# A change to a kernel

A Trainium2 kernel in Tile. Each change is traced through the code before it is run; then its result is given, and at the end why.

## The inputs

From the reference program:

~~~python
D_MODEL = 1024
BATCH = 1
SEQ = 512
DEPTH = 2
N_META = 16
CHUNK = 64
SUB = 16
RET_HEADS = 4
RET_DK = 128
RET_DV = 128
GLA_HEADS = 4
GLA_DK = 64
GLA_DV = 128
GLA_GATE_RANK = 16
GLA_TAU = 16.0
D_FF = 2816
CONV_W = 3
ROPE_BASE = 10000.0
EPS = 1e-6
RET_QK = RET_HEADS * RET_DK
RET_V = RET_HEADS * RET_DV
GLA_QK = GLA_HEADS * GLA_DK
GLA_V = GLA_HEADS * GLA_DV
D_MIX = RET_V + GLA_V
IN_SPLITS = (RET_QK, RET_QK, RET_V, RET_V, GLA_QK, GLA_QK, GLA_V, GLA_V, GLA_GATE_RANK)
IN_WIDTH = 2 * RET_QK + 2 * RET_V + 2 * GLA_QK + 2 * GLA_V + GLA_GATE_RANK
kernel_name = "hybrid_retention_gla_convffn"
_drawn_inputs = setup_inputs
def setup_inputs(seed: int = 0) -> dict:
    key = jax.random.key(seed)
    ks = jax.random.split(key, 18)
    nrm = lambda k, shape, s: jax.random.normal(k, shape, jnp.float32) * s
    gain = lambda k, shape: 1.0 + 0.02 * jax.random.normal(k, shape, jnp.float32)
    return {
        "x": nrm(ks[0], (BATCH, SEQ, D_MODEL), 1.0),
        "meta_tokens": nrm(ks[1], (N_META, D_MODEL), 1.0),
        "pre_mix_norm": gain(ks[2], (DEPTH, D_MODEL)),
        "w_in": nrm(ks[3], (DEPTH, D_MODEL, IN_WIDTH), D_MODEL ** -0.5),
        "gla_gate_w2": nrm(ks[4], (DEPTH, GLA_GATE_RANK, GLA_QK), GLA_GATE_RANK ** -0.5),
        "gla_gate_b": nrm(ks[5], (DEPTH, GLA_QK), 0.1),
        "ret_norm_w": gain(ks[6], (DEPTH, RET_V)),
        "gla_norm_w": gain(ks[7], (DEPTH, GLA_V)),
        "w_out": nrm(ks[8], (DEPTH, D_MIX, D_MODEL), D_MIX ** -0.5),
        "post_mix_norm": gain(ks[9], (DEPTH, D_MODEL)),
        "pre_ffn_norm": gain(ks[10], (DEPTH, D_MODEL)),
        "ffn_up": nrm(ks[11], (DEPTH, D_MODEL, 2 * D_FF), D_MODEL ** -0.5),
        "ffn_conv_w": nrm(ks[12], (DEPTH, CONV_W, 2 * D_FF), CONV_W ** -0.5),
        "ffn_conv_b": nrm(ks[13], (DEPTH, 2 * D_FF), 0.02),
        "ffn_down": nrm(ks[14], (DEPTH, D_FF, D_MODEL), D_FF ** -0.5),
        "post_ffn_norm": gain(ks[15], (DEPTH, D_MODEL)),
    }
def setup_inputs(seed=0):
    import zlib
    import numpy as np
    out = dict(_drawn_inputs(seed))
    spreads = {}
    factors = {'ret_norm_w': 2.885, 'gla_norm_w': 3.08, 'post_ffn_norm': 2.822}
    for name, (base, spread) in spreads.items():
        noise = np.random.default_rng([zlib.crc32(name.encode()), seed]).standard_normal(out[name].shape)
        drawn = base * np.exp(spread * noise) if base else spread * noise
        out[name] = __import__('jax').numpy.asarray(drawn.astype(out[name].dtype))
    for name, factor in factors.items():
        out[name] = (out[name] * factor).astype(out[name].dtype)
    return out
~~~

## The kernel

This version passes the check below. Parts that the changes do not touch are left out, as marked.

~~~python
import math
from contextlib import ExitStack
import concourse.bass as bass
import concourse.tile as tile
from concourse import mybir
from concourse._compat import with_exitstack
F16 = mybir.dt.float16
F32 = mybir.dt.float32
U8 = mybir.dt.uint8
AF = mybir.ActivationFunctionType
ALU = mybir.AluOpType
P = 128
NMETA = 16
SEQ = 512
L = NMETA + SEQ
D = 1024
KD = D // P
DEPTH = 2
INW = 3600
DFF = 2816
KF = DFF // P
NH = 4
EPS = 1e-6
TAU = 16.0
ROPE_BASE = 10000.0
CHUNKS = [(0, 128), (128, 128), (256, 128), (384, 128), (512, 16)]
SPLIT = 256
LEVELS = [1, 2, 4, 8, 16, 32, 64]
WX = [400, 272, 144, 16]
SX = 8.0
SW = 128.0
SA = 8.0
# ... lines 33 to 80 stand in the diff
        for _ in range(n):
            i = 0
            while i < len(self.bg):
                try:
                    if next(self.bg[i]) is None:
                        break
# ... lines 87 to 92 stand in the diff
    def g(self, shape, dt=F32, name="g"):
        return self.gen.tile(shape, dt, tag="g", name=name)
    def sm(self, shape, name, dt=F32, bufs=None):
        return self.small.tile(shape, dt, tag=name, name=name, **({"bufs": bufs} if bufs else {}))
    def mm(self, shape, name="mm"):
        return self.pmm.tile(shape, F32, tag="mm", name=name)
    def mx(self, shape, name="mx"):
        return self.pmx.tile(shape, F32, tag="mx", name=name)
# ... lines 101 to 131 stand in the diff
        self.sinT = c.tile([P, L], F32, name="sinT")
        self.dtab = c.tile([P, NH, L], F32, name="dtab")
        self.mask = c.tile([P, len(LEVELS), 64], U8, name="mask")
# ... lines 135 to 143 stand in the diff
        r = self.sm([P, 8], "rs_r")
        nc.vector.tensor_scalar(out=t[:w, :n], in0=ss, scalar1=scale, scalar2=eps, op0=ALU.mult, op1=ALU.add)
        nc.gpsimd.tensor_tensor(out=r[:w, :n], in0=t[:w, :n], in1=self.mhalf[:w, :n], op=ALU.pow)
        return r
# ... lines 148 to 154 stand in the diff
        w = n // nk
        st = self.mx([P, 8], "nst")
# ... lines 157 to 168 stand in the diff
            nc.scalar.activation(acc[:, :n], src, AF.Square)
        else:
            sq = self.sm([P, 272], "sq", bufs=3)
# ... lines 172 to 181 stand in the diff
            nc.vector.scalar_tensor_tensor(out=t[:, :n], in0=m[k][:, n0:n1], scalar=self.par[:, rpost + k : rpost + k + 1],
# ... lines 183 to 241 stand in the diff
            for k in range(KD):
                if k % 4 == 0:
                    yield
# ... lines 245 to 251 stand in the diff
        self.blocks, self.key = [], {}
# ... lines 253 to 290 stand in the diff
        self.product(ps, [(u, k) for k in range(KD)], self.xh, n0, n1, m=m)
        evac(ps[:m, : n1 - n0], n0, n1)
    def vt_evac(self, vt):
        return lambda ps, n0, n1: self.nc.scalar.activation(vt[:, n0:n1], ps, AF.Copy, scale=IXW)
    def v_natural(self, vt):
        nc = self.nc
        vn = self.g([P, 4, P], F32, "vn")
        vnt = self.sm([16, P], "vnt", bufs=6)
        pt = self.mx([P, 4, P], "ptv")
        pt2 = self.mx([P, P], "ptv2")
        for j in range(4):
            nc.tensor.transpose(pt[:, j, :], vt[:, j * P : (j + 1) * P], self.ident)
        nc.tensor.transpose(pt2[:16, :], vt[:, 512:528], self.ident)
        nc.scalar.activation(vn, pt, AF.Copy)
        nc.scalar.activation(vnt, pt2[:16, :], AF.Copy)
        return lambda j: vn[:, j, :] if j < 4 else vnt
    def head_out(self, blocks, vn, wcol, gate, slot, ret):
        nc = self.nc
        o = self.mx([P, 4, P], "o")
        o2 = self.mx([P, P], "o2")
        for i in range(5):
            wi = CHUNKS[i][1]
            dst = o[:, i, :] if i < 4 else o2[:wi, :]
            for j in range(i + 1):
                wj = CHUNKS[j][1]
                nc.tensor.matmul(dst, blocks(j, i)[:wj], vn(j), start=j == 0, stop=j == i)
        yield
        mv = self.sm([P, 5, 2], "mv")
        nc.gpsimd.memset(mv[:, 4, :], 1.0)
        for i in range(5):
            wi = CHUNKS[i][1]
            src = o[:, i, :] if i < 4 else o2[:wi, :]
            st = self.sm([P, 6], "bst", bufs=8)
            nc.vector.bn_stats(out=st[:wi], in_=src)
            nc.vector.bn_aggr(out=mv[:wi, i, :], in_=st[:wi])
        if ret:
            r = self.rstd(mv[:, :, 1], 5, 1.0, EPS)
        else:
            q = self.sm([P, 5], "ms")
            nc.vector.tensor_tensor(out=q, in0=mv[:, :, 0], in1=mv[:, :, 0], op=ALU.mult)
            nc.vector.tensor_tensor(out=q, in0=q, in1=mv[:, :, 1], op=ALU.add)
            r = self.rstd(q, 5, 1.0, EPS * 64.0)
        yield
        on = self.g([P, 4, P], F32, "on")
        ont = self.sm([16, P], "ont", bufs=8)
        onv = lambda i: on[:, i, :] if i < 4 else ont
        for i in range(5):
            wi = CHUNKS[i][1]
            src = o[:, i, :] if i < 4 else o2[:wi, :]
            if ret:
                nc.vector.tensor_scalar(out=onv(i), in0=src, scalar1=mv[:wi, i, 0:1], scalar2=r[:wi, i : i + 1],
                                        op0=ALU.subtract, op1=ALU.mult)
            else:
                nc.vector.tensor_scalar(out=onv(i), in0=src, scalar1=r[:wi, i : i + 1], scalar2=None, op0=ALU.mult)
        while gate[0] is None:
            yield "waits"
        merged = self.merged[slot] = self.g([P, 2, L], F16, "merged")
        for t0, t1, n0, n1 in [(0, 2, 0, SPLIT), (2, 5, SPLIT, L)]:
            yield
            pt = self.mx([P, 272], "pto")
            for t in range(t0, t1):
                c0, w = CHUNKS[t]
                nc.tensor.transpose(pt[:, c0 - n0 : c0 - n0 + w], onv(t), self.ident[:w, :w])
            t = self.sm([P, 272], "tmp")
            n = n1 - n0
            nc.vector.scalar_tensor_tensor(out=t[:, :n], in0=pt[:, :n], scalar=self.par[:, wcol : wcol + 1], in1=gate[0][:, n0:n1],
                                           op0=ALU.mult, op1=ALU.mult)
            self.split(merged, t[:, :n], n0, n1)
    def rope(self, ps, dst, n0, n1):
        nc = self.nc
        n = n1 - n0
        b = self.sm([P, 272], "tmp")
        nc.vector.tensor_tensor(out=dst[:, n0:n1], in0=ps, in1=self.cosT[:, n0:n1], op=ALU.mult)
        nc.vector.tensor_tensor(out=b[0:64, :n], in0=ps[64:128], in1=self.sinT[64:128, n0:n1], op=ALU.mult)
        nc.vector.tensor_tensor(out=b[64:128, :n], in0=ps[0:64], in1=self.sinT[0:64, n0:n1], op=ALU.mult)
        nc.gpsimd.tensor_tensor(out=dst[:, n0:n1], in0=dst[:, n0:n1], in1=b[:, :n], op=ALU.add)
    def ret_scores(self, hd, kT, qT, res):
        nc = self.nc
        pa, pb, pc = self.g([P, L], F32, "pa"), self.g([P, 400], F32, "pb"), self.g([P, 432], F32, "pc")
        tiles = [pa, pb, pc[:, 0:272], pc[:, 272:416], pc[:, 416:432]]
        for j in range(5):
            c0, w = CHUNKS[j]
# ... lines 373 to 379 left out
    def gla_decay(self, l, gaT, pr, res):
        nc = self.nc
        col = R_GB + 2 * l + pr
# ... lines 383 to 385 left out
        for n0, n1 in ((0, SPLIT), (SPLIT, L)):
# ... lines 387 to 392 left out
        nc.scalar.activation(e, e, AF.Exp, scale=-1.0)
# ... lines 394 to 397 left out
        nc.scalar.activation(a, nb, AF.Exp, scale=0.25 / TAU)
# ... lines 399 to 401 left out
    def gla_scores(self, kq, a, res):
# ... lines 403 to 419 left out
        tot, toff = a, 0
        for li, lv in enumerate(LEVELS):
# ... lines 422 to 426 left out
            p0, b0, t0, l0 = [list(d) for d in k0.ap]
            both = bass.AP(tensor=k0.tensor, offset=k0.offset, ap=[p0, b0, [L + lv, 2], l0])
            nc.scalar.activation(v(x[:, 0]), both, AF.Copy)
            nc.vector.tensor_tensor(out=v(x[:, 1]), in0=both, in1=v(x[:, 0]), op=ALU.subtract)
            t2 = tot[:, : n // lv].rearrange("p (b two) -> p b two", two=2)
            nc.gpsimd.tensor_tensor(out=k0[:, :, 0, :], in0=k0[:, :, 0, :], in1=t2[:, :, 1:2].to_broadcast([P, nb, lv]), op=ALU.mult)
            q1 = v(qT[:, :n])[:, :, 1, :]
            nc.vector.tensor_tensor(out=q1, in0=q1, in1=t2[:, :, 0:1].to_broadcast([P, nb, lv]), op=ALU.mult)
            tn = tots[:, toff : toff + nb]
            toff += nb
            nc.vector.tensor_tensor(out=tn, in0=t2[:, :, 0], in1=t2[:, :, 1], op=ALU.mult)
            tot = tn
            for h in range(2):
                pb = self.mx([P, 512], "lps")
                ps, pst = pb[:, :256].rearrange("p (c t) -> p c t", c=4), pb[:16, 256:264]
                hs = slice(64 * h, 64 * h + 64)
                for c in range(5 if lv <= 8 else 4):
                    c0, w = CHUNKS[c]
                    keys = [x[hs, i, c0 : c0 + w] for i in range(2)]
                    qs = [v(x[hs, i, c0 : c0 + w])[:, :, 1, :] for i in range(2)]
# ... lines 447 to 452 left out
                else:
                    o4 = dg[h].rearrange("p c (b two l) -> p c b two l", two=2, l=lv)[:, :, :, 1, :]
                    m4 = self.mask[:, li, None, :].rearrange("p o (b l) -> p o b l", l=lv).to_broadcast([P, 4, 64 // lv, lv])
                    nc.vector.copy_predicated(o4, m4, ps.rearrange("p c (b l) -> p c b l", l=lv))
                if lv <= 8:
                    o4 = dt[:, h].rearrange("p (b two l) -> p b two l", two=2, l=lv)[:, :, 1, :]
                    m4 = self.mask[:16, li, :8].rearrange("p (b l) -> p b l", l=lv)
                    nc.vector.copy_predicated(o4, m4, pst.rearrange("p (b l) -> p b l", l=lv))
            yield
        kx = self.g([P, 2, 512], F16, "kx")
        self.split(kx, kT[:, :512], 0, 512)
        yield
# ... lines 465 to 469 left out
        for j in (2, 1, 0):
            nc.vector.tensor_scalar(out=qx[j][:, P:], in0=qx[j + 1], scalar1=tot[:, j + 1 : j + 2], scalar2=None, op0=ALU.mult)
        qha, qhb = self.g([P, 2, 400], F16, "qha"), self.g([P, 2, 432], F16, "qhb")
# ... lines 473 to 475 left out
        yield
        xs = []
        for h in range(2):
            hs = slice(64 * h, 64 * h + 64)
            row = []
            for j in range(4):
                ps = self.mx([P, 400], "xps")
# ... lines 483 to 488 left out
                if j < 2:
                    xt = self.g([P, 400 if j == 0 else 432], F32, "xsc")
                t = xt[:, :wj] if j < 2 else xt[:, 272:416] if j == 2 else xt[:, 416:432]
                nc.scalar.activation(t, ps[:, :wj], AF.Copy)
                row.append(t)
            xs.append(row)
            yield
        def blocks(h):
            def f(j, i):
                if i == j:
                    return dg[h][:, j, :] if j < 4 else dt[:, h, :]
                b = P * (i - j - 1)
                return xs[h][j][:, b : b + CHUNKS[i][1]]
            return f
        res["sc"] = [blocks(0), blocks(1)]
    def mixer(self, l):
        nc = self.nc
        self.merged = [None] * KD
# ... lines 507 to 516 stand in the diff
                    out[nm, h] = self.g([16, L] if nm == "ga" else [P, L], F32, nm)
                t = out[nm, h]
                if nm in ("rk", "rq"):
                    self.rope(ps, t, n0, n1)
                else:
                    nc.scalar.activation(t[:, n0:n1], ps, AF.Silu if nm in gates_n else AF.Copy, scale=IXW)
            return f
        gates_n = ("gr", "rg")
        kq = [self.gen.tile([P, 2, L], F32, tag="kq", name="kq", bufs=2) for _ in range(2)]
        for pr in range(2):
            out["gk", pr], out["gq", pr] = kq[pr][:, 0, :], kq[pr][:, 1, :]
        def gla(pr):
            res = {}
            yield from self.gla_decay(l, out["ga", 0], pr, res)
            yield from self.gla_scores(kq[pr], res["a"], res)
            for h in range(2):
                hd = 2 * pr + h
                while ("gv", hd) not in vnat:
                    yield "waits"
                yield from self.head_out(res["sc"][h], vnat["gv", hd], R_GLA + 4 * l + hd, gates["gr", hd], 4 + hd, False)
        def ret(hd):
            res = {}
            yield from self.ret_scores(hd, out["rk", hd], out["rq", hd], res)
            while ("rv", hd) not in vnat:
                yield "waits"
            yield from self.head_out(res["sc"], vnat["rv", hd], R_RET + 4 * l + hd, gates["rg", hd], hd, True)
        def vtr(key):
            vnat[key] = self.v_natural(out[key])
            yield
        def done(nm, h):
            if (nm, h) == ("gq", 1):
                self.spawn(gla(0))
                self.spawn(gla(1))
            elif nm in ("gv", "rv"):
                self.bg.insert(0, vtr((nm, h)))
            elif nm == "rq":
# ... lines 553 to 566 stand in the diff
    def out_proj(self, l):
        nc = self.nc
# ... lines 569 to 585 stand in the diff
        lo = 0 if l < DEPTH - 1 else NMETA
        av = []
        us = {}
        def conv(u, c, col):
            ci = lambda i: 88 + (l * 3 + i) * 44 + col
            nc.vector.tensor_scalar(out=c[:, lo:L], in0=u[:, 2 + lo : 2 + L], scalar1=self.cvec[:, ci(2) : ci(2) + 1],
                                    scalar2=self.cvec[:, l * 44 + col : l * 44 + col + 1], op0=ALU.mult, op1=ALU.add)
# ... lines 593 to 634 stand in the diff
        m = [self.g([P, L], F32, "m") for _ in range(KD)]
# ... lines 636 to 656 stand in the diff
        for i in range(2):
# ... lines 658 to 691 stand in the diff
        final(1)
        part(1, (2,))
        final(2)
        part(1, (3,))
        final(3)
    def run(self):
# ... lines 698 to 713 stand in the diff
    Kern(ctx, tc, a).run()
_INS = ["x", "meta_tokens", "pre_mix_norm", "w_in", "gla_gate_w2", "gla_gate_b", "ret_norm_w", "gla_norm_w", "w_out",
        "post_mix_norm", "pre_ffn_norm", "ffn_up", "ffn_conv_w", "ffn_conv_b", "ffn_down", "post_ffn_norm"]
def _constants():
    import numpy as np
    c = {"c_ident": np.eye(P, dtype=np.float32)}
    half = 64
    inv = (ROPE_BASE ** (-(np.arange(half, dtype=np.float32) / np.float32(half)).astype(np.float64))).astype(np.float32)
    ang = (inv[:, None] * np.arange(L, dtype=np.float32)[None, :]).astype(np.float64)
    cos, sin = np.cos(ang) * IXW, np.sin(ang) * IXW
    c["c_cos"] = np.concatenate([cos, cos]).astype(np.float32)
    c["c_sin"] = np.concatenate([sin, -sin]).astype(np.float32)
    diff = np.arange(L)[None, :] - np.arange(P)[:, None]
    dec = np.zeros((P, NH, L))
    for h in range(NH):
        dec[:, h, :] = np.where(diff >= 0, np.exp(np.log(1.0 - 2.0 ** (-5.0 - h)) * np.maximum(diff, 0)), 0.0) * 128 ** -0.5
    c["c_decay"] = dec.reshape(P, NH * L).astype(np.float32)
    s = np.arange(P)[:, None]
    masks = []
    for lv in LEVELS:
        b = np.arange(64)[None, :] // lv
        masks.append((s // (2 * lv) == b) & (s % (2 * lv) < lv))
    c["c_mask"] = np.concatenate(masks, axis=1).astype(np.float32)
    return c
def kernel(**inputs):
    import numpy as np
    import concourse.bacc as bacc
    from concourse.bass_utils import run_bass_kernel_spmd
    nc = bacc.Bacc("TRN2", target_bir_lowering=False, num_devices=1)
    arrays, a = {}, {}
    src = {n: np.ascontiguousarray(inputs[n]) for n in _INS}
    src.update(_constants())
    for n, v in src.items():
        arrays[f"in_{n}"] = v
        a[n] = nc.dram_tensor(f"in_{n}", v.shape, mybir.dt.from_np(v.dtype), kind="ExternalInput").ap()
    a["out"] = nc.dram_tensor("out_0", (1, SEQ, D), F32, kind="ExternalOutput").ap()
# ... lines 750 to 753 left out
~~~

## The check

Each version is built for the chip and then run in the instruction-level simulator with its race detector on. The run must end, and the outputs must be finite and agree with the reference within bounds. A version can fail by a data race, a semaphore race, a deadlock, NaN or inf, wrong values, a read of memory that it has not written, or a refusal by the build. The simulator fills memory that was never written with NaN and refuses most reads of bytes that still belong to an earlier tile. Tile gives a tile its slot at its first write; tiles of one tag take their slots in the order in which the code first writes them, while other ready work may be reordered; a deadlock over slots is found when the kernel is built.

## Change 1, to the kernel above

~~~diff
--- before.py
+++ after.py
@@ -33,48 +33,47 @@
 IXW = 1.0 / (SX * SW)
 IW = 1.0 / SW
 TICK = 2
+STAGES = 5
+UNITS = 12
+SLOTS = 35
+AHEAD = 9
+LEAD = 8
+ULEAD = 4
 IAW = 1.0 / (SA * SW)
 C_RQ, C_RK, C_RV, C_RG, C_GQ, C_GK, C_GV, C_GR, C_GA = 0, 512, 1024, 1536, 2048, 2304, 2560, 3072, 3584
 R_PRE, R_POST, R_PREF, R_POSTF, R_RET, R_GLA, R_GB = 0, 16, 32, 48, 64, 72, 80
 NROW = 84
+TILES = [("ga", 0)] + [(nm, h) for nm, n in (("gk", 2), ("gq", 2), ("gv", 4)) for h in range(n)]
+TILES += [(nm, 2 * i + j) for i in range(2) for nm in ("rk", "rq", "rv") for j in range(2)]
+TILES += [(nm, h) for nm in ("gr", "rg") for h in range(4)]
+KPARTS = ((0, 8), (8, 8), (16, 6))
 class Block:
-    def __init__(self, kern, src, nk, cols, width, tag):
-        self.kern, self.src, self.nk, self.cols, self.width = kern, src, nk, cols, width
-        self.tag = tag
-        self.done = False
+    def __init__(self, kern, src, nk, c0, w):
+        self.kern, self.src, self.nk, self.c0, self.w = kern, src, nk, c0, w
+        self.unit = None
     def fetch(self):
-        if self.done:
+        if self.unit is not None:
             return
-        self.done = True
         nc = self.kern.nc
-        n = sum(w for _, w in self.cols)
-        st = self.kern.stage.tile([P, self.nk * n], F32, tag="stage", name="st")
-        stv = st.rearrange("p (k c) -> p k c", k=self.nk)
-        off = 0
-        for c0, w in self.cols:
-            nc.sync.dma_start(stv[:, :, off : off + w], self.src[:, c0 : c0 + w].rearrange("(k p) c -> p k c", p=P))
-            off += w
-        self.units = []
-        for o in range(0, n, self.width):
-            w = min(self.width, n - o)
-            u = self.kern.wpool.tile([P, 2, self.nk, w], F16, tag="unit", name="unit")
-            s = stv[:, :, o : o + w]
-            nc.scalar.activation(u[:, 0], s, AF.Copy, scale=SW)
-            nc.vector.scalar_tensor_tensor(out=u[:, 1], in0=s, scalar=SW, in1=u[:, 0], op0=ALU.mult, op1=ALU.subtract)
-            self.units.append(u)
+        st = self.kern.stage.tile([P, self.nk, self.w], F32, tag="stage", name="st")
+        nc.sync.dma_start(st, self.src[:, self.c0 : self.c0 + self.w].rearrange("(k p) c -> p k c", p=P))
+        u = self.unit = self.kern.wpool.tile([P, 2, self.nk, self.w], F16, tag="unit", name="unit")
+        nc.scalar.activation(u[:, 0], st, AF.Copy, scale=SW)
+        nc.vector.scalar_tensor_tensor(out=u[:, 1], in0=st, scalar=SW, in1=u[:, 0], op0=ALU.mult, op1=ALU.subtract)
 class Kern:
     def __init__(self, ctx, tc, a):
         self.tc, self.nc, self.a = tc, tc.nc, a
         nc = self.nc
         pool = lambda name, bufs, **kw: ctx.enter_context(tc.tile_pool(name=name, bufs=bufs, **kw))
         self.const = pool("const", 1)
-        self.stage = pool("stage", 2)
-        self.wpool = pool("wpool", 12)
-        self.gen = pool("gen", 36)
+        self.stage = pool("stage", STAGES)
+        self.wpool = pool("wpool", UNITS)
+        self.gen = pool("gen", SLOTS)
         self.small = pool("small", 4)
         self.pmm = pool("pmm", 3, space=bass.MemoryType.PSUM)
         self.pmx = pool("pmx", 5, space=bass.MemoryType.PSUM)
         self.bg = []
+        self.rate = 1
     def spawn(self, gen):
         self.bg.append(gen)
     def tick(self, n=1):
@@ -87,6 +86,11 @@
                     i += 1
                 except StopIteration:
                     self.bg.pop(i)
+    def finish(self, gen):
+        if gen in self.bg:
+            self.bg.remove(gen)
+        for _ in gen:
+            pass
     def drain(self):
         while self.bg:
             self.tick(TICK)
@@ -101,31 +105,43 @@
     def constants(self):
         nc, a, c = self.nc, self.a, self.const
         self.ident = c.tile([P, P], F32, name="ident")
+        self.ones = c.tile([P, P], F32, name="ones")
+        self.mhalf = c.tile([P, 8], F32, name="mhalf")
+        self.par = c.tile([P, NROW], F32, name="par")
+        self.pars = c.tile([P, 48], F32, name="pars")
+        self.cvec = c.tile([P, 4 * 88], F32, name="cvec")
+        nc.gpsimd.memset(self.mhalf, -0.5)
+        nc.gpsimd.memset(self.ones, 1.0)
         nc.sync.dma_start(self.ident, a["c_ident"])
+    def first_gains(self):
+        nc, a = self.nc, self.a
+        r0 = self.g([P, P], F32, "rows")
+        nc.sync.dma_start(r0[:16, :], a["pre_mix_norm"].rearrange("l (t p) -> (l t) p", p=P))
+        pt = self.mx([P, 16], "ptc")
+        nc.tensor.transpose(pt, r0[:16, :], self.ident[:16, :16])
+        nc.vector.tensor_copy(self.par[:, 0:16], pt)
+        nc.vector.tensor_scalar(out=self.pars[:, 0:16], in0=pt, scalar1=SX, scalar2=None, op0=ALU.mult)
+    def gains(self):
+        nc, a = self.nc, self.a
         rows = [self.g([P, P], F32, "rows") for i in range(5)]
-        r0 = rows[0]
-        for nm, off in (("pre_mix_norm", R_PRE), ("post_mix_norm", R_POST), ("pre_ffn_norm", R_PREF), ("post_ffn_norm", R_POSTF),
+        for nm, off in (("post_mix_norm", R_POST), ("pre_ffn_norm", R_PREF), ("post_ffn_norm", R_POSTF),
                         ("ret_norm_w", R_RET), ("gla_norm_w", R_GLA), ("gla_gate_b", R_GB)):
             n = 2 * a[nm].shape[1] // P
-            nc.scalar.dma_start(r0[off : off + n, :], a[nm].rearrange("l (t p) -> (l t) p", p=P))
-        nc.scalar.dma_start(rows[1][:88, :], a["ffn_conv_b"].rearrange("l (t p) -> (l t) p", p=P))
+            nc.sync.dma_start(rows[0][off - 16 : off - 16 + n, :], a[nm].rearrange("l (t p) -> (l t) p", p=P))
+        nc.sync.dma_start(rows[1][:88, :], a["ffn_conv_b"].rearrange("l (t p) -> (l t) p", p=P))
         cw = a["ffn_conv_w"].rearrange("l i (t p) -> (l i t) p", p=P)
         for i in range(3):
-            nc.scalar.dma_start(rows[2 + i][:88, :], cw[88 * i : 88 * (i + 1), :])
+            nc.sync.dma_start(rows[2 + i][:88, :], cw[88 * i : 88 * (i + 1), :])
+        yield
         pt = self.mx([P, 512], "ptc")
-        nc.tensor.transpose(pt[:, :NROW], r0[:NROW, :], self.ident[:NROW, :NROW])
+        n = NROW - 16
+        nc.tensor.transpose(pt[:, :n], rows[0][:n, :], self.ident[:n, :n])
         for i in range(4):
             nc.tensor.transpose(pt[:, 96 + 88 * i : 96 + 88 * (i + 1)], rows[1 + i][:88, :], self.ident[:88, :88])
-        self.par = c.tile([P, NROW], F32, name="par")
-        nc.vector.tensor_copy(self.par, pt[:, :NROW])
-        self.cvec = c.tile([P, 4 * 88], F32, name="cvec")
+        nc.vector.tensor_copy(self.par[:, 16:], pt[:, :n])
+        nc.vector.tensor_scalar(out=self.pars[:, 16:], in0=pt[:, :32], scalar1=SX, scalar2=None, op0=ALU.mult)
         nc.vector.tensor_copy(self.cvec, pt[:, 96 : 96 + 352])
-        self.pars = c.tile([P, 48], F32, name="pars")
-        nc.vector.tensor_scalar(out=self.pars, in0=self.par[:, 0:48], scalar1=SX, scalar2=None, op0=ALU.mult)
-        self.ones = c.tile([P, P], F32, name="ones")
-        nc.gpsimd.memset(self.ones, 1.0)
-        self.mhalf = c.tile([P, 8], F32, name="mhalf")
-        nc.gpsimd.memset(self.mhalf, -0.5)
+        yield
     def mixer_constants(self):
         nc, a, c = self.nc, self.a, self.const
         self.cosT = c.tile([P, L], F32, name="cosT")
@@ -135,9 +151,12 @@
         mf = self.g([P, len(LEVELS), 64], F32, "maskf")
         nc.sync.dma_start(mf, a["c_mask"].rearrange("p (l c) -> p l c", l=len(LEVELS)))
         nc.gpsimd.tensor_copy(out=self.mask, in_=mf)
+        yield
         nc.sync.dma_start(self.cosT, a["c_cos"])
         nc.sync.dma_start(self.sinT, a["c_sin"])
+        yield
         nc.sync.dma_start(self.dtab, a["c_decay"].rearrange("p (h t) -> p h t", h=NH))
+        yield
     def rstd(self, ss, n, scale, eps, w=P):
         nc = self.nc
         t = self.sm([P, 8], "rs_t")
@@ -148,7 +167,7 @@
     def split(self, dst, src, n0, n1):
         self.nc.scalar.activation(dst[:, 0, n0:n1], src, AF.Copy)
         self.nc.vector.tensor_tensor(out=dst[:, 1, n0:n1], in0=src, in1=dst[:, 0, n0:n1], op=ALU.subtract)
-    def token_rstd(self, acc, n0, n1):
+    def token_rstd(self, acc, n0, n1, out):
         nc = self.nc
         n = n1 - n0
         nk = next(i for i in range(1, 9) if n % i == 0 and n // i <= P)
@@ -157,12 +176,13 @@
         for i in range(nk):
             nc.tensor.matmul(st[:w, i : i + 1], acc[:, i * w : (i + 1) * w], self.ones[:, :1], start=True, stop=True)
         r = self.rstd(st[:w, :nk], nk, 1.0 / D, EPS, w)
+        yield
         bc = self.mx([P, 272], "nbc")
         for i in range(nk):
             dg = self.sm([P, P], "ndg")
             nc.vector.tensor_scalar(out=dg[:w, :w], in0=self.ident[:w, :w], scalar1=r[:w, i : i + 1], scalar2=None, op0=ALU.mult)
             nc.tensor.matmul(bc[:, i * w : (i + 1) * w], self.ones[:w, :], dg[:w, :w], start=True, stop=True)
-        return bc
+        out.append(bc)
     def sumsq(self, acc, k, src, n, last):
         nc = self.nc
         if k == 0:
@@ -172,10 +192,13 @@
             nc.scalar.activation(sq[:, :n], src, AF.Square)
             eng = nc.vector if last else nc.gpsimd
             eng.tensor_tensor(out=acc[:, :n], in0=acc[:, :n], in1=sq[:, :n], op=ALU.add)
-    def post_norm(self, m, acc, n0, n1, rpost):
+    def norms(self, m, acc, xh, n0, n1, rpost, rpre):
         nc = self.nc
         n = n1 - n0
-        bc = self.token_rstd(acc, n0, n1)
+        yield
+        out = []
+        yield from self.token_rstd(acc, n0, n1, out)
+        bc = out[0]
         acc2 = self.sm([P, 272], "acc", bufs=4)
         for k in range(KD):
             t = self.sm([P, 272], "tmp")
@@ -183,59 +206,71 @@
                                            in1=bc[:, :n], op0=ALU.mult, op1=ALU.mult)
             nc.gpsimd.tensor_tensor(out=self.h[:, k, n0:n1], in0=self.h[:, k, n0:n1], in1=t[:, :n], op=ALU.add)
             self.sumsq(acc2, k, self.h[:, k, n0:n1], n, True)
-        return acc2
-    def pre_norm(self, acc2, xh, n0, n1, rpre):
-        nc = self.nc
-        n = n1 - n0
-        bc = self.token_rstd(acc2, n0, n1)
+            if k in (3, 6):
+                yield
+        yield
+        yield from self.token_rstd(acc2, n0, n1, out)
+        bc = out[1]
         for k in range(KD):
             t = self.sm([P, 272], "tmp")
             nc.vector.scalar_tensor_tensor(out=t[:, :n], in0=self.h[:, k, n0:n1], scalar=self.pars[:, rpre + k : rpre + k + 1],
                                            in1=bc[:, :n], op0=ALU.mult, op1=ALU.mult)
             self.split(xh[k], t[:, :n], n0, n1)
-    def product(self, ps, units, rhs, n0, n1, m=P, first=True, last=True):
+    def product(self, ps, units, rhs, n0, n1, m=P):
         nc = self.nc
         n = n1 - n0
         tot = len(units)
-        for i, (u, k, x) in enumerate(zip(units, range(tot), rhs)):
-            w, kk = u
-            st, sp = first and i == 0, last and i == tot - 1
-            nc.tensor.matmul(ps[:m, :n], w[:, 0, kk, :m], x[:, 0, n0:n1], start=st, stop=False)
+        for i, ((w, kk), x) in enumerate(zip(units, rhs)):
+            nc.tensor.matmul(ps[:m, :n], w[:, 0, kk, :m], x[:, 0, n0:n1], start=i == 0, stop=False)
             nc.tensor.matmul(ps[:m, :n], w[:, 0, kk, :m], x[:, 1, n0:n1], start=False, stop=False)
-            nc.tensor.matmul(ps[:m, :n], w[:, 1, kk, :m], x[:, 0, n0:n1], start=False, stop=sp)
+            nc.tensor.matmul(ps[:m, :n], w[:, 1, kk, :m], x[:, 0, n0:n1], start=False, stop=i == tot - 1)
+            if i % 8 == 7 and i + 1 < tot:
+                self.tick(self.rate)
     def load_x(self):
         nc, a = self.nc, self.a
         self.xh = [self.g([P, 2, L], F16, "xh") for _ in range(KD)]
         self.h = self.const.tile([P, KD, L], F32, name="h")
-        ss = self.const.tile([P, 8], F32, name="ss")
-        nc.vector.memset(ss, 1.0)
-        xs, ys = [], []
+        self.ss = self.const.tile([P, 10], F32, name="ss")
+        nc.vector.memset(self.ss, 1.0)
+        self.xs = []
         for t, (c0, w) in enumerate(CHUNKS):
-            xt = self.wpool.tile([P, D], F32, tag="unit", name="xt")
-            if t == 0:
-                nc.sync.dma_start(xt[:NMETA, :], a["meta_tokens"])
-                nc.sync.dma_start(xt[NMETA:, :], a["x"][0, : P - NMETA, :])
-            else:
-                nc.sync.dma_start(xt[:w, :], a["x"][0, c0 - NMETA : c0 - NMETA + w, :])
-            xs.append(xt)
-        for t, (c0, w) in enumerate(CHUNKS):
-            y = self.wpool.tile([P, D], F32, tag="unit", name="yt")
-            nc.scalar.activation(y[:w], xs[t][:w], AF.Square, accum_out=ss[:w, t : t + 1])
-            r = self.rstd(ss[:, t : t + 1], 1, 1.0 / D, EPS)
-            nc.vector.tensor_scalar(out=y[:w], in0=xs[t][:w], scalar1=r[:w, 0:1], scalar2=None, op0=ALU.mult)
-            ys.append(y)
-        groups = [(0, 2, 0, 256), (2, 5, 256, 528)]
-        for t0, t1, n0, n1 in groups:
-            for k in range(KD):
-                pt = self.mx([P, 272], "ptx")
-                for t in range(t0, t1):
-                    c0, w = CHUNKS[t]
-                    nc.tensor.transpose(pt[:, c0 - n0 : c0 - n0 + w], ys[t][:w, k * P : (k + 1) * P], self.ident[:w, :w])
-                n = n1 - n0
-                nc.scalar.activation(self.xh[k][:, 0, n0:n1], pt[:, :n], AF.Copy, scale=self.pars[:, R_PRE + k : R_PRE + k + 1])
-                nc.vector.scalar_tensor_tensor(out=self.xh[k][:, 1, n0:n1], in0=pt[:, :n], scalar=self.pars[:, R_PRE + k : R_PRE + k + 1],
-                                               in1=self.xh[k][:, 0, n0:n1], op0=ALU.mult, op1=ALU.subtract)
-        self.xs = xs
+            xt = [self.g([P, 512], F32, "xt") for _ in range(2)]
+            for i in range(2):
+                sl = slice(512 * i, 512 * (i + 1))
+                if t == 0:
+                    nc.sync.dma_start(xt[i][:NMETA, :], a["meta_tokens"][:, sl])
+                    nc.sync.dma_start(xt[i][NMETA:, :], a["x"][0, : P - NMETA, sl])
+                else:
+                    nc.sync.dma_start(xt[i][:w, :], a["x"][0, c0 - NMETA : c0 - NMETA + w, sl])
+            self.xs.append(xt)
+            if t == 1:
+                self.first_gains()
+    def first_xh(self, t0, t1, n0, n1):
+        nc = self.nc
+        n = n1 - n0
+        ys = {}
+        for t in range(t0, t1):
+            w = CHUNKS[t][1]
+            y = ys[t] = [self.g([P, 512], F32, "yt") for _ in range(2)]
+            for i in range(2):
+                nc.scalar.activation(y[i][:w], self.xs[t][i][:w], AF.Square, accum_out=self.ss[:w, 2 * t + i : 2 * t + i + 1])
+            s = self.sm([P, 1], "sst")
+            nc.vector.tensor_tensor(out=s, in0=self.ss[:, 2 * t : 2 * t + 1], in1=self.ss[:, 2 * t + 1 : 2 * t + 2], op=ALU.add)
+            r = self.rstd(s, 1, 1.0 / D, EPS)
+            for i in range(2):
+                nc.vector.tensor_scalar(out=y[i][:w], in0=self.xs[t][i][:w], scalar1=r[:w, 0:1], scalar2=None, op0=ALU.mult)
+            yield
+        for k in range(KD):
+            pt = self.mx([P, 272], "ptx")
+            for t in range(t0, t1):
+                c0, w = CHUNKS[t]
+                nc.tensor.transpose(pt[:, c0 - n0 : c0 - n0 + w], ys[t][k // 4][:w, k % 4 * P : (k % 4 + 1) * P], self.ident[:w, :w])
+            gain = self.pars[:, R_PRE + k : R_PRE + k + 1]
+            nc.scalar.activation(self.xh[k][:, 0, n0:n1], pt[:, :n], AF.Copy, scale=gain)
+            nc.vector.scalar_tensor_tensor(out=self.xh[k][:, 1, n0:n1], in0=pt[:, :n], scalar=gain,
+                                           in1=self.xh[k][:, 0, n0:n1], op0=ALU.mult, op1=ALU.subtract)
+            if k % 2:
+                yield
     def raw_h(self):
         nc = self.nc
         for t0, t1, n0, n1 in [(0, 2, 0, 256), (2, 5, 256, 528)]:
@@ -245,7 +280,7 @@
                 pt = self.mx([P, 272], "pth")
                 for t in range(t0, t1):
                     c0, w = CHUNKS[t]
-                    nc.tensor.transpose(pt[:, c0 - n0 : c0 - n0 + w], self.xs[t][:w, k * P : (k + 1) * P], self.ident[:w, :w])
+                    nc.tensor.transpose(pt[:, c0 - n0 : c0 - n0 + w], self.xs[t][k // 4][:w, k % 4 * P : (k % 4 + 1) * P], self.ident[:w, :w])
                 nc.scalar.activation(self.h[:, k, n0:n1], pt[:, : n1 - n0], AF.Copy)
     def plan(self):
         a = self.a
@@ -253,38 +288,28 @@
         def add(key, *args):
             self.key[key] = len(self.blocks)
             self.blocks.append(Block(self, *args))
+        cols = {"rk": C_RK, "rq": C_RQ, "rv": C_RV, "rg": C_RG, "gk": C_GK, "gq": C_GQ, "gv": C_GV, "gr": C_GR}
         for l in range(DEPTH):
-            w = a["w_in"][l]
-            add((l, "ga"), w, KD, [(C_GA, 16)], 128, "u")
-            for nm, c0, n in (("gk", C_GK, 1), ("gq", C_GQ, 1), ("gv", C_GV, 2)):
-                for i in range(n):
-                    add((l, nm, i), w, KD, [(c0 + 256 * i, 256)], 128, "u")
-            two = lambda nm, c0, i: add((l, nm, i), w, KD, [(c0 + 256 * i, 256)], 128, "u")
-            for i in range(2):
-                for nm, c0 in (("rk", C_RK), ("rq", C_RQ), ("rv", C_RV)):
-                    two(nm, c0, i)
-            for nm, c0 in (("gr", C_GR), ("rg", C_RG)):
-                two(nm, c0, 0)
-                two(nm, c0, 1)
-            for i in range(4):
-                add((l, "out", i), a["w_out"][l], KD, [(256 * i, 256)], 128, "u")
-            for i in range(KF // 2):
-                add((l, "upa", i), a["ffn_up"][l], KD, [(256 * i, 256)], 128, "u")
-                add((l, "upg", i), a["ffn_up"][l], KD, [(DFF + 256 * i, 256)], 128, "u")
+            for nm, h in TILES:
+                add((l, nm, h), a["w_in"][l], KD, *((C_GA, 16) if nm == "ga" else (cols[nm] + P * h, P)))
+            for i in range(KD):
+                add((l, "out", i), a["w_out"][l], KD, P * i, P)
+            for i in range(KF):
+                add((l, "upa", i), a["ffn_up"][l], KD, P * i, P)
+                add((l, "upg", i), a["ffn_up"][l], KD, DFF + P * i, P)
             if l < DEPTH - 1:
-                for i in range(4):
-                    for kk, nk in ((0, 8), (8, 8), (16, 6)):
-                        add((l, "dn", i, kk), a["ffn_down"][l][kk * P : (kk + nk) * P], nk, [(256 * i, 256)], 128, "u")
+                for i in range(KD):
+                    for kk, nk in KPARTS:
+                        add((l, "dn", i, kk), a["ffn_down"][l][kk * P : (kk + nk) * P], nk, P * i, P)
             else:
                 for i in range(2):
                     for kk in range(0, KF, 2):
-                        add((l, "dn", i, kk), a["ffn_down"][l][kk * P : (kk + 2) * P], 2, [(512 * i, 512)], 512, "u")
-        self.ahead = 4
-    def block(self, *key):
+                        add((l, "dn", i, kk), a["ffn_down"][l][kk * P : (kk + 2) * P], 2, 512 * i, 512)
+    def block(self, *key, ahead=AHEAD):
         i = self.key[key]
-        for j in range(i, min(len(self.blocks), i + self.ahead)):
+        for j in range(i, min(len(self.blocks), i + ahead)):
             self.blocks[j].fetch()
-        return self.blocks[i].units
+        return self.blocks[i].unit
     def project(self, u, evac, half, m=P):
         n0, n1 = ((0, SPLIT), (SPLIT, L))[half]
         ps = self.mm([P, 272], "pj")
@@ -507,10 +532,6 @@
         self.w2 = self.g([16, 256], F32, "w2")
         nc.sync.dma_start(self.w2, self.a["gla_gate_w2"][l])
         out, vnat, gates = {}, {}, {("gr", h): [None] for h in range(4)} | {("rg", h): [None] for h in range(4)}
-        tiles = [("ga", 0)]
-        tiles += [(nm, h) for nm, n in (("gk", 2), ("gq", 2), ("gv", 4)) for h in range(n)]
-        tiles += [(nm, 2 * i + j) for i in range(2) for nm in ("rk", "rq", "rv") for j in range(2)]
-        tiles += [(nm, h) for nm in ("gr", "rg") for h in range(4)]
         def evac(nm, h):
             def f(ps, n0, n1):
                 if (nm, h) not in out:
@@ -553,14 +574,16 @@
                 self.spawn(ret(h))
             elif nm in gates_n:
                 gates[nm, h][0] = out[nm, h]
-        lead = 6
-        seq = [(t, 0) for t in tiles[:lead]] + [(t, 1) for t in tiles[:lead]] + [(t, hf) for t in tiles[lead:] for hf in range(2)]
-        for (nm, h), half in seq:
-            u = self.block(l, *((nm,) if nm == "ga" else (nm, h // 2)))[h % 2 if nm != "ga" else 0]
-            self.project(u, evac(nm, h), half, m=16 if nm == "ga" else P)
+        self.rate = TICK
+        seq = [(t, 0) for t in TILES[:LEAD]] + [(t, 1) for t in TILES[:LEAD]] + [(t, hf) for t in TILES[LEAD:] for hf in range(2)]
+        for i, ((nm, h), half) in enumerate(seq):
+            if i == LEAD:
+                self.finish(self.later)
+            self.project(self.block(l, nm, h), evac(nm, h), half, m=16 if nm == "ga" else P)
             if half:
                 done(nm, h)
             self.tick(TICK)
+        self.rate = 1
         self.drain()
     def halves(self, l):
         return ((0 if l < DEPTH - 1 else 14, SPLIT), (SPLIT, L))
@@ -569,17 +592,20 @@
         m = [self.g([P, L], F32, "m") for _ in range(KD)]
         xh = [self.g([P, 2, L], F16, "xh") for _ in range(KD)]
         order = [4, 5, 6, 7, 0, 1, 2, 3]
+        gens = []
         for n0, n1 in self.halves(l):
             acc = self.sm([P, 272], "acc", bufs=4)
             for ct in range(KD):
-                u = self.block(l, "out", ct // 2)[ct % 2]
+                u = self.block(l, "out", ct)
                 ps = self.mm([P, 272], "po")
                 self.product(ps, [(u, k) for k in order], [self.merged[k] for k in order], n0, n1)
                 nc.scalar.activation(m[ct][:, n0:n1], ps[:, : n1 - n0], AF.Copy, scale=IW)
                 self.sumsq(acc, ct, m[ct][:, n0:n1], n1 - n0, ct == KD - 1)
-            acc2 = self.post_norm(m, acc, n0, n1, R_POST + 8 * l)
-            self.pre_norm(acc2, xh, n0, n1, R_PREF + 8 * l)
-        self.xh = xh
+                self.tick()
+            gens.append(self.norms(m, acc, xh, n0, n1, R_POST + 8 * l, R_PREF + 8 * l))
+            self.spawn(gens[-1])
+        self.finish(gens[0])
+        self.xh, self.later = xh, gens[1]
     def ffn_up(self, l):
         nc = self.nc
         base = 0 if l < DEPTH - 1 else 14
@@ -593,42 +619,42 @@
             for i in (1, 0):
                 nc.vector.scalar_tensor_tensor(out=c[:, lo:L], in0=u[:, i + lo : i + L], scalar=self.cvec[:, ci(i) : ci(i) + 1],
                                                in1=c[:, lo:L], op0=ALU.mult, op1=ALU.add)
-        def one(key, i, s, half):
+        def one(key, i, half):
             n0, n1 = self.halves(l)[half]
-            unit = self.block(l, key, i)[s]
+            unit = self.block(l, key, i)
             if half == 0:
                 u = self.g([P, 2 + L], F32, "u")
                 if l < DEPTH - 1:
                     nc.gpsimd.memset(u[:, 0:2], 0.0)
-                us[(key, i, s)] = u
-            u = us[(key, i, s)]
+                us[key, i] = u
+            u = us[key, i]
             ps = self.mm([P, 272], "pu")
             self.product(ps, [(unit, k) for k in range(KD)], self.xh, n0, n1)
             nc.scalar.activation(u[:, 2 + n0 : 2 + n1], ps[:, : n1 - n0], AF.Copy, scale=IXW)
-        def finish(i, s):
-            col = 2 * i + s
+            self.tick()
+        def finish(col):
             ca = self.g([P, L], F32, "ca")
             cg = self.g([P, L], F32, "cg")
-            conv(us.pop(("upa", i, s)), ca, col)
-            conv(us.pop(("upg", i, s)), cg, KF + col)
+            conv(us.pop(("upa", col)), ca, col)
+            conv(us.pop(("upg", col)), cg, KF + col)
             nc.scalar.activation(ca[:, lo:], ca[:, lo:], AF.Gelu_apprx_tanh)
             nc.vector.scalar_tensor_tensor(out=cg[:, lo:], in0=ca[:, lo:], scalar=SA, in1=cg[:, lo:], op0=ALU.mult, op1=ALU.mult)
             t = self.g([P, 2, L], F16, "ffa")
             self.split(t, cg[:, lo:], lo, L)
             av.append(t)
-        lead = 3
-        pairs = [(i, x) for i in range(KF // 2) for x in range(2)]
         for half in range(2):
-            for i, x in pairs[:lead]:
-                one("upa", i, x, half)
-                one("upg", i, x, half)
-        for i, x in pairs[:lead]:
-            finish(i, x)
-        for i, x in pairs[lead:]:
+            for i in range(ULEAD):
+                one("upa", i, half)
+                one("upg", i, half)
+            if half == 0:
+                self.finish(self.later)
+        for i in range(ULEAD):
+            finish(i)
+        for i in range(ULEAD, KF):
             for half in range(2):
-                one("upa", i, x, half)
-                one("upg", i, x, half)
-            finish(i, x)
+                one("upa", i, half)
+                one("upg", i, half)
+            finish(i)
         return av
     def ffn_down(self, l, av):
         nc = self.nc
@@ -636,21 +662,24 @@
         xh = [self.g([P, 2, L], F16, "xh") for _ in range(KD)]
         accs = [self.sm([P, 272], "acc", bufs=4) for _ in range(2)]
         hv = ((0, SPLIT), (SPLIT, L))
+        gens = []
         for g in range(2):
             for half, (n0, n1) in enumerate(hv):
                 for ct in range(4 * g, 4 * g + 4):
                     ps = self.mm([P, 272], "pd")
                     units = []
-                    for kk, nk in ((0, 8), (8, 8), (16, 6)):
-                        u = self.block(l, "dn", ct // 2, kk)[ct % 2]
+                    for kk, nk in KPARTS:
+                        u = self.block(l, "dn", ct, kk, ahead=12 if half == 0 else AHEAD)
                         units += [(u, k) for k in range(nk)]
                     self.product(ps, units, av, n0, n1)
                     nc.scalar.activation(m[ct][:, n0:n1], ps[:, : n1 - n0], AF.Copy, scale=IAW)
                     self.sumsq(accs[half], ct, m[ct][:, n0:n1], n1 - n0, ct == KD - 1)
+                    self.tick()
                 if g == 1:
-                    acc2 = self.post_norm(m, accs[half], n0, n1, R_POSTF + 8 * l)
-                    self.pre_norm(acc2, xh, n0, n1, R_PRE + 8 * (l + 1))
-        self.xh = xh
+                    gens.append(self.norms(m, accs[half], xh, n0, n1, R_POSTF + 8 * l, R_PRE + 8 * (l + 1)))
+                    self.spawn(gens[-1])
+        self.finish(gens[0])
+        self.xh, self.later = xh, gens[1]
     def last_down(self, l, av):
         nc = self.nc
         gbc = [self.g([P, 512], F32, "gbc") for _ in range(2)]
@@ -658,34 +687,52 @@
             nc.gpsimd.dma_start(gbc[i], self.a["post_ffn_norm"][l : l + 1, 512 * i : 512 * (i + 1)].to_broadcast([P, 512]))
         ys = [[self.g([P, 512], F32, "yo") for _ in range(2)] for _ in range(4)]
         ss = self.sm([P, 8], "sso", bufs=1)
+        keep = {}
         def part(i, toks):
-            pss = [self.mm([P, 512], "pl") for _ in toks]
+            pss = [self.mm([P, 512], "pl") if i or j < 3 else self.mx([P, 512], "pl") for j, _ in enumerate(toks)]
             for k in range(KF):
-                u = self.block(l, "dn", i, k // 2 * 2)[0]
+                u = self.block(l, "dn", i, k // 2 * 2)
                 for ps, t in zip(pss, toks):
                     c0 = NMETA + P * t
                     xa, xb = av[k][:, 0, c0 : c0 + P], av[k][:, 1, c0 : c0 + P]
                     nc.tensor.matmul(ps, xa, u[:, 0, k % 2, :], start=k == 0, stop=False)
                     nc.tensor.matmul(ps, xa, u[:, 1, k % 2, :], start=False, stop=False)
                     nc.tensor.matmul(ps, xb, u[:, 0, k % 2, :], start=False, stop=k == KF - 1)
+                if k % 4 == 3:
+                    self.tick()
             for ps, t in zip(pss, toks):
-                nc.vector.tensor_scalar(out=ys[t][i], in0=ps, scalar1=IAW, scalar2=None, op0=ALU.mult)
+                if i == 0:
+                    nc.vector.tensor_scalar(out=ys[t][0], in0=ps, scalar1=IAW, scalar2=None, op0=ALU.mult)
+                else:
+                    keep[t] = ps
                 sq = self.g([P, 512], F32, "sqo")
-                nc.scalar.activation(sq, ys[t][i], AF.Square, accum_out=ss[:, 2 * t + i : 2 * t + i + 1])
+                nc.scalar.activation(sq, ps, AF.Square, scale=IAW, accum_out=ss[:, 2 * t + i : 2 * t + i + 1])
         def final(t):
             c0 = NMETA + P * t
             s = self.sm([P, 1], "sst")
             nc.vector.tensor_tensor(out=s, in0=ss[:, 2 * t : 2 * t + 1], in1=ss[:, 2 * t + 1 : 2 * t + 2], op=ALU.add)
             r = self.rstd(s, 1, 1.0 / D, EPS)
+            rw = self.sm([P, 1], "rw")
+            nc.vector.tensor_scalar(out=rw, in0=r[:, 0:1], scalar1=IAW, scalar2=None, op0=ALU.mult)
+            for i in (1, 0):
+                sl = slice(512 * i, 512 * (i + 1))
+                y = ys[t][i]
+                nc.vector.scalar_tensor_tensor(out=y, in0=keep[t] if i else y, scalar=rw[:, 0:1] if i else r[:, 0:1], in1=gbc[i],
+                                               op0=ALU.mult, op1=ALU.mult)
+                nc.vector.tensor_tensor(out=y, in0=y, in1=hps[t][i], op=ALU.add)
+                nc.sync.dma_start(self.a["out"][0, P * t : P * (t + 1), sl], y)
+        hps = {}
+        def residual(t):
+            c0 = NMETA + P * t
+            hps[t] = [self.g([P, 512], F32, "hp") for _ in range(2)]
             for i in range(2):
-                sl = slice(512 * i, 512 * (i + 1))
                 hp = self.mx([P, 4, P], "hp")
                 for k in range(4):
                     nc.tensor.transpose(hp[:, k, :], self.h[:, 4 * i + k, c0 : c0 + P], self.ident)
-                y = ys[t][i]
-                nc.vector.scalar_tensor_tensor(out=y, in0=y, scalar=r[:, 0:1], in1=gbc[i], op0=ALU.mult, op1=ALU.mult)
-                nc.vector.tensor_tensor(out=y, in0=y, in1=hp.rearrange("p a b -> p (a b)"), op=ALU.add)
-                nc.sync.dma_start(self.a["out"][0, P * t : P * (t + 1), sl], y)
+                nc.scalar.activation(hps[t][i], hp.rearrange("p a b -> p (a b)"), AF.Copy)
+                yield
+        for t in range(4):
+            self.spawn(residual(t))
         part(0, (0, 1, 2, 3))
         part(1, (0, 1))
         final(0)
@@ -698,16 +745,19 @@
         self.plan()
         self.constants()
         self.load_x()
-        self.mixer_constants()
+        self.finish(self.first_xh(0, 2, 0, SPLIT))
+        self.block(0, "ga", 0, ahead=3)
+        self.later = self.first_xh(2, 5, SPLIT, L)
+        for gen in (self.later, self.gains(), self.mixer_constants(), self.raw_h()):
+            self.spawn(gen)
         for l in range(DEPTH):
-            if l == 0:
-                self.spawn(self.raw_h())
             self.mixer(l)
             self.out_proj(l)
             av = self.ffn_up(l)
             if l < DEPTH - 1:
                 self.ffn_down(l, av)
             else:
+                self.finish(self.later)
                 self.last_down(l, av)
 @with_exitstack
 def hybrid_trunk(ctx: ExitStack, tc: tile.TileContext, a):
~~~

### Trace

1. The diff hunk by hunk.
- Constants: STAGES 5, UNITS 12, SLOTS 35, AHEAD 9, LEAD 8, ULEAD 4; `gen` goes from 36 to 35 slots, `stage` from 2 × 8192 B to 5 × 4096 B.
- `Block`: one unit per block, of 128 columns (16 for `ga`, 512 columns × 2 for the last down product).
- `tick`, `finish`: `finish` takes a generator out of `bg` and runs it out.
- `constants`, `first_gains`, `gains`, `mixer_constants`: parameter loads on the sync queue, partly as generators.
- `token_rstd`, `norms`: generators with yields; banks in tag `mx`, sums in tag `acc`.
- `product`: ticks after every 8 units, if more units follow.
- `load_x`, `first_xh`, `raw_h`: x moves from `wpool` to ten [P,512] tiles of tag `g`.
- `plan`, `block`: new keys, `ahead`.
- `mixer`, `out_proj`, `ffn_up`, `ffn_down`: the second-half norm is deferred as `self.later`.
- `last_down`: fourth bank from `mx`, `keep[t]` holds PSUM, `residual` puts the residual into `hps`, eight `g` tiles.
- `run`: spawns the generators.

2. Space. `stage` grows 4096 B, `gen` shrinks by one slot of about 2120 B, and `ss` and `rw` add little. Growth is near 2 KiB; the total cannot be formed, because tiles of `gla_scores` stand in omitted lines. Left open.

3. Layer 0 start: who writes names before use? `self.pars[:, 0:16]` is written by `first_gains` inside `load_x`, before `first_xh` reads `gain`. `self.par[:, 16:]`, `cosT`, `mask` and `dtab` come from generators. `first_xh(2,5)` yields 3 + 4 times, `gains` 2, `mixer_constants` 3, `raw_h` 4. Two ticks follow each projection, so eight projections give 16 ticks, exactly 7 + 2 + 3 + 4. The first `rope` comes at i = 18 and gla starts at i = 12. `par` row offsets: rows[0] starts at `off - 16`, n = 68, copied to `par[:, 16:]`, 68 columns. That agrees.

4. Is the second half of `xh` read before it is written? In `mixer`, `if i == LEAD: self.finish(self.later)` precedes the first half-1 projection. In `ffn_up`, `if half == 0: self.finish(self.later)` precedes half 1. First halves are closed by `self.finish(gens[0])`, and in `run` by `self.finish(self.first_xh(0, 2, 0, SPLIT))`. All reads follow their writes.

5. The `acc` tag has 4 buffers: two sums and two `acc2` per stage. Each pair dies in its own `norms` before the next stage's sums. No shortage.

6. `wpool` in `ffn_down`: half 0 of a group needs 12 units, again in half 1, while `ahead=12` asks up to 11 further ones. Those first writes stall until half 1 frees units. Half 1 itself needs no new unit, so other ready work proceeds. The same holds for LEAD and ULEAD, where eight units are held. The stall resolves itself.

7. `g` slots in `ffn_down`: 22 `ffa` + 8 `m` = 30, leaving 5 for `xh`. The sixth `xh` waits for `av`, whose last readers, the half-1 products, take no new `g` slot; only PSUM `mm`, `sq` and units. This too resolves.

8. `g` slots in `ffn_up` at i = 21: `xh` 8 + `av` 21 + two `u` + `ca` = 32, then no higher. Fits. The mixer's peak depends on omitted tiles and cannot be counted.

9. `g` slots in `last_down`, counted in code order with 35. Does the new `hps` fit? Every `av` tile is a `g` tile (`t = self.g([P, 2, L], F16, "ffa")`), KF = 22, and all are read until `part(1, (3,))`. `gbc` takes 2, read until `final(3)`. So 24 are held at the start.
`bg` holds exactly the four residuals, since `self.finish(self.later)` ran before. In `part(0, ...)`, `if k % 4 == 3: self.tick()` fires at k = 3, 7, 11, 15, 19: five ticks. Tick 1 writes hps[0][0], tick 2 hps[0][1]; tick 3 meets StopIteration, pops and writes hps[1][0]; tick 4 hps[1][1]; tick 5 hps[2][0]. Held: 29.
After the loop, `ys[t][0]` for four tokens: 33. Each `sqo` is written and released, a peak of 34. Still inside.

10. `part(1, (0, 1))` ticks five more times. Tick 6 writes hps[2][1] (34), tick 7 hps[3][0] (35), tick 8, at k = 11, hps[3][1]: the 36th. Holders: 22 `av`, 2 `gbc`, 4 `ys[t][0]`, 7 `hps`; 35 slots are full. Can anything free one without a new `g` slot?
- `ys[0][0]` and `hps[0]` go at `final(0)`. It reads `ss[:, 0:2]`; column 1 is written by `nc.scalar.activation(sq, ps, AF.Square, scale=IAW, accum_out=...)` of `part(1, (0, 1))`, whose `sq = self.g(...)` is a `g` tile first written after hps[3][1] in code order. It is stuck behind it. `final(0)` also first-writes `ys[0][1]`, another `g` tile.
- `final(1)` to `final(3)` stand behind the same `sqo` and their own.
- `av` goes when `part(1, (3,))` has run. Its matmuls need an `mm` bank: `[self.mm(...) if i or j < 3 else self.mx(...)]` with i = 1 takes `mm`, and pmm has 3.

11. Banks for that last route. `part(1, (0, 1))` takes two, read later through `keep[0]` and `keep[1]`; `part(1, (2,))` takes the third, kept by `keep[2]`. `part(1, (3,))` needs a fourth first write, so bank 0 must be released by `final(0)`: `in0=keep[t] if i else y`. But `final(0)` waits for the `sqo` slot, which waits for hps[3][1], which waits for an `av` release, which waits for `part(1, (3,))`. That cycle is closed. Reordering does not break it: even part 2's matmuls done early release no `av`, as part 3 still reads each one.

12. Check of the count's soft spots. `xh` and `m` of layer 1 have no readers after `ffn_up`, so they are rightly left out. The `sqo` tiles of part 0 have no reader and are also gone. The residual source `self.h` is in `const`. 22 + 2 + 4 + 8 = 36 stands, and at least one more is required for `sqo`, then one for `ys[0][1]`.

13. Other new operands. `nc.scalar.activation(sq, ps, ...)` reads PSUM and `scalar_tensor_tensor` with `in0=keep[t]` takes one PSUM tensor input, which the Trainium skill's PSUM page allows. `rw` carries IAW, so the scale of the kept half is right. Nothing wrong there.

14. Weighing. The cycle over `g` slots and `mm` banks in `last_down` follows from printed counts and holds on every schedule that keeps first writes in code order, so it should be found when the kernel is built. Space is a lesser doubt. The expected outcome is a deadlock.

Verdict before the run: it deadlocks (chance of passing: 5 in 100).

### Result

The version deadlocked.

~~~text
DeadlockException: Deadlock detected!
Tile hp_15938 (needed by I-15974, InstActivation from kernel.py::732) is waiting for a slot of tag 'g' of pool 'gen' (bufs=35); all of that tag's slots are held by ffa_13118, ffa_13131, ffa_13144, ffa_13157, ffa_13286, ffa_13415, ffa_13544, ffa_13673, ffa_13802, ffa_13931, ffa_14060, ffa_14189, ffa_14318, ffa_14447, ffa_14576, ffa_14705, ffa_14834, ffa_14963, ffa_15092, ffa_15221, ffa_15350, ffa_15479, gbc_15482, gbc_15483, hp_15557, hp_15558, hp_15687, hp_15688, hp_15817, hp_15818, hp_15937, yo_15486, yo_15488, yo_15490, yo_15492.
Tile pl_16150 (needed by I-16151, InstMatmult from kernel.py::698) is waiting for a slot of tag 'mm' of pool 'pmm' (bufs=3); all of that tag's slots are held by pl_15866, pl_15867, pl_16067.
If the tiles on a line above must be live at the same time, raise bufs= for their tag or give some of them another tag.
  line 800, in kernel: with tile.TileContext(nc) as tc:
~~~

## Trying a fix

Steps 9 to 11 found this: hp_15938 is hps[3][1], the 36th `g` tile beside 22 `ffa`, two `gbc`, four `yo` and seven `hp`; pl_16150 is the bank of `part(1, (3,))`. Residuals 2 and 3 must wait until `final(1)` has been written.

~~~diff
--- before.py
+++ after.py
@@ -732,5 +732,5 @@
                 nc.scalar.activation(hps[t][i], hp.rearrange("p a b -> p (a b)"), AF.Copy)
                 yield
-        for t in range(4):
+        for t in range(2):
             self.spawn(residual(t))
         part(0, (0, 1, 2, 3))
@@ -738,4 +738,6 @@
         final(0)
         final(1)
+        for t in (2, 3):
+            self.spawn(residual(t))
         part(1, (2,))
         final(2)
~~~

Before `final(0)` the lasting `g` tiles are 22 + 2 + 4 + 4 = 32, so both `sqo` tiles and both `ys[t][1]` fit in 35, and the two finals free eight slots. The five ticks of `part(1, (2,))` write all four late halves, before `final(2)` and `final(3)` look them up. Banks then free in order. A race or wrong value that the build stop hid remains possible, but none is visible in the printed lines. Chance of passing: 87 in 100.

The patched version passed the check.

The run confirms the cure: the deadlock is gone and the check passes; the patched version was not run on a chip. Given up is the overlap of residuals 2 and 3 with `part(0, ...)` and `part(1, (0, 1))`. "must wait" is too strong: with only residual 3 moved, 34 tiles leave a slot for each `sqo` in turn. The 32 tiles, both `sqo` and both `ys[t][1]` make 36 together; they fit because `sqo` tiles leave first.

## Why change 1 failed

Tile's rule decides: tiles of one tag get slots at their first writes, in code order, so a slot must come free without a later first write of that tag. Before the change, `final` read the residual from PSUM, `in1=hp.rearrange("p a b -> p (a b)")`, and took no `g` tile for it. Each `ps` was copied into `ys[t][i]`, so no `mm` bank waited for a `final`.

On a chip. The build stops while the instructions are being ordered, so no program exists and nothing reaches a chip.

The trace in hindsight. The forecast was right, by the true cause. Steps 9 to 11 decided it, with the count of `g` tiles and the `mm` bank that closes the last way out. Steps 2 and 8 left open the space total and the mixer's peak, which rest on omitted lines; the message names neither, and the patched version passed with the same pool sizes. Step 13 named no second fault, and the run showed none.

To carry over. When a change moves an early-made result from PSUM into a shared tag, or holds PSUM banks longer, count the tag's holders at each first write in code order. Where a first write finds every slot held, some release must need neither that write, nor a later first write of that tag, nor a bank whose own release waits for one of them.
